# A change to a kernel

A Trainium2 kernel in raw Bass. Each change is traced through the code before it is run; then its result is given, and at the end why.

## The inputs

From the reference program:

~~~python
D_MODEL = 2048
BATCH = 1
SEQ = 256
DEPTH = 2
CHUNK = 64
Q_BLOCK = 128
N_MEM = 256
MAX_OFFSET = 4096
H_A = 4
DK_A = 64
DV_A = 2 * DK_A
H_B = 6
D_B = 128
FORGET_BIAS_CENTRE = 2.0
H_C = 6
Q_LORA = 512
KV_LORA = 256
D_NOPE = 64
D_ROPE = 32
DV_C = 128
ROPE_THETA = 10000.0
D_MIX = H_A * DV_A + H_B * D_B + H_C * DV_C
SPLIT_SIZES = (H_A * 2 * DK_A, H_A * 2 * DK_A, H_A * DV_A,
               H_B * D_B, H_B * D_B, H_B * D_B, H_B,
               Q_LORA, KV_LORA, D_ROPE)
D_IN = 2 * H_A * 2 * DK_A + H_A * DV_A + 3 * H_B * D_B + H_B + Q_LORA + KV_LORA + D_ROPE
N_BUCKETS = 32
MAX_DISTANCE = 512
H_X = 4
D_X = 128
D_FF = 4096
CONV_W = 3
EPS = 1e-6
NEG_INF = -1e30
kernel_name = "hymba_style_diff_fox_mla_streaming_trunk"
_drawn_inputs = setup_inputs
def setup_inputs(seed: int = 0) -> dict:
    key = jax.random.key(seed)
    ks = jax.random.split(key, 22)
    f32 = jnp.float32
    def nrm(k, shape, scale):
        return jax.random.normal(k, shape, f32) * scale
    def gain(k, shape):
        return 1.0 + 0.05 * jax.random.normal(k, shape, f32)
    x = nrm(ks[0], (BATCH, SEQ, D_MODEL), 1.0)
    mem = nrm(ks[1], (BATCH, N_MEM, D_MODEL), 1.0)
    offset = jax.random.randint(ks[2], (BATCH, 1), 0, MAX_OFFSET, dtype=jnp.int32)
    positions = offset + jnp.arange(SEQ, dtype=jnp.int32)[None, :]
    rel_bias = nrm(ks[3], (N_BUCKETS, H_A), 0.5)
    w_in = nrm(ks[4], (DEPTH, D_MODEL, D_IN), D_MODEL ** -0.5)
    b_forget = FORGET_BIAS_CENTRE + 0.5 * jax.random.normal(ks[5], (DEPTH, H_B), f32)
    lam = nrm(ks[6], (DEPTH, 4, DK_A), 0.1)
    q_norm = gain(ks[7], (DEPTH, Q_LORA))
    kv_norm = gain(ks[8], (DEPTH, KV_LORA))
    w_uq = nrm(ks[9], (DEPTH, Q_LORA, H_C * (D_NOPE + D_ROPE)), Q_LORA ** -0.5)
    w_ukv = nrm(ks[10], (DEPTH, KV_LORA, H_C * (D_NOPE + DV_C)), KV_LORA ** -0.5)
    head_norm = gain(ks[11], (DEPTH, D_MIX))
    w_out = nrm(ks[12], (DEPTH, D_MIX, D_MODEL), D_MIX ** -0.5)
    norm_gains = gain(ks[13], (DEPTH, 6, D_MODEL))
    mem_norm = gain(ks[14], (DEPTH, D_MODEL))
    wq_x = nrm(ks[15], (DEPTH, D_MODEL, H_X * D_X), D_MODEL ** -0.5)
    wkv_x = nrm(ks[16], (DEPTH, D_MODEL, 2 * H_X * D_X), D_MODEL ** -0.5)
    wo_x = nrm(ks[17], (DEPTH, H_X * D_X, D_MODEL), (H_X * D_X) ** -0.5)
    w_up = nrm(ks[18], (DEPTH, D_MODEL, 2 * D_FF), D_MODEL ** -0.5)
    conv_w = nrm(ks[19], (DEPTH, CONV_W, 2 * D_FF), CONV_W ** -0.5)
    conv_b = nrm(ks[20], (DEPTH, 2 * D_FF), 0.02)
    w_down = nrm(ks[21], (DEPTH, D_FF, D_MODEL), D_FF ** -0.5)
    return {"x": x, "mem": mem, "positions": positions, "rel_bias": rel_bias,
            "w_in": w_in, "b_forget": b_forget, "lam": lam, "q_norm": q_norm,
            "kv_norm": kv_norm, "w_uq": w_uq, "w_ukv": w_ukv, "head_norm": head_norm,
            "w_out": w_out, "norm_gains": norm_gains, "mem_norm": mem_norm,
            "wq_x": wq_x, "wkv_x": wkv_x, "wo_x": wo_x, "w_up": w_up,
            "conv_w": conv_w, "conv_b": conv_b, "w_down": w_down}
def setup_inputs(seed=0):
    import zlib
    import numpy as np
    out = dict(_drawn_inputs(seed))
    spreads = {}
    factors = {'conv_b': 2.82}
    for name, (base, spread) in spreads.items():
        noise = np.random.default_rng([zlib.crc32(name.encode()), seed]).standard_normal(out[name].shape)
        drawn = base * np.exp(spread * noise) if base else spread * noise
        out[name] = jnp.asarray(drawn.astype(out[name].dtype))
    for name, factor in factors.items():
        out[name] = (out[name] * factor).astype(out[name].dtype)
    return out
~~~

## The kernel

This version passes the check below. Parts that the changes do not touch are left out, as marked.

~~~python
from contextlib import ExitStack
import numpy as np
import concourse.bass as bass
from concourse import mybir
F32 = mybir.dt.float32
F32R = mybir.dt.float32r
BF16 = mybir.dt.bfloat16
I32 = mybir.dt.int32
ALU = mybir.AluOpType
ACT = mybir.ActivationFunctionType
AX = mybir.AxisListType.X
P = 128
D, SEQ, DEPTH = 2048, 256, 2
TB = SEQ // P
KC = D // P
H_A, DK_A, H_B, D_B, H_C = 4, 64, 6, 128, 6
Q_LORA, KV_LORA, D_NOPE, D_ROPE = 512, 256, 64, 32
D_FF, H_X, D_X, CHUNK = 4096, 4, 128, 64
DQ_C = D_NOPE + D_ROPE
# ... lines 20 to 24 left out
PW = 1024
RAW = 8
SPL = 4
# ... lines 28 to 45 left out
P_DOWN = P_UP + 8 * UPG
NPIECES = P_DOWN + 64
SEVEN = [0, 2, 4, 6, 8, 10]
PASS_HEAD, PASS_TAIL = [1, 3], [[14, 15], [12, 14, 15]]
PASS_MID = [[5, 0, 7, 2, 9, 4, 11, 6, 13, 8, 12, 10], [0, 5, 2, 7, 4, 9, 6, 11, 8, 13, 10]]
COMBS = UPG // 2 - 1
DOWN_RAW, DOWN_SPLITS, DOWN_FREED = [], [], []
# ... lines 53 to 73 left out
NSPLITS = P_DOWN + len(DOWN_SPLITS)
# ... lines 75 to 80 left out
G_OUT = len(W_IN_GROUPS)
G_MEMK, G_WQ, G_MEMV, G_WO, G_DOWN, NGROUPS = G_OUT + 4, G_OUT + 6, G_OUT + 8, G_OUT + 9, G_OUT + 13, G_OUT + 17
# ... lines 83 to 111 left out
OUT_BLOCKS = ((0, 3), (3, 5), (5, 7), (7, 8))
# ... lines 113 to 131 left out
    ("y_root", 2, 0), ("upd_tile", 2, 0, 0), ("hi", 2), ("turn", ("h1_0", 0)), ("high", ("h1_0", 0)),
# ... lines 133 to 146 left out
    after = {}
# ... lines 148 to 169 left out
    for i, part in ((0, "squares"), (2 if layer else 3, "rstd"), (4 if layer else 5, "scale"), (5, "rope_k")):
# ... lines 171 to 173 left out
    for i, part in enumerate(("abs", "exp", "one", "ln", "log_f")):
# ... lines 175 to 242 left out
        steps.extend(sorted(after.get(p, []), key=lambda s: s[0] != "evac"))
# ... lines 244 to 298 left out
        self.eng, self.sem, self.n = eng, sem, 0
    def done(self, ins):
        ins.then_inc(self.sem, 1)
        self.n += 1
        self.eng.wait_ge(self.sem, self.n)
def build(nc, stream, x_in, x_t_in, mem_in, mem_t_in, pos_in, consts_in, cols_in, rows_in, lam_in, gains_in, out):
    with ExitStack() as ctx:
        def sem(name):
            return ctx.enter_context(nc.semaphore(name))
# ... lines 308 to 314 left out
        w_hi = sb("w_hi", [P, SPL, PW], 32 * K, F32R)
        w_lo = sb("w_lo", [P, SPL, PW], 48 * K, F32R)
# ... lines 317 to 320 left out
        BIG = 112 * K
# ... lines 322 to 362 left out
        act_t = sb("act_t", [P, 2 * KC, 2, SEQ], BIG, F32R)
        gain_f = sb("gain_f", [P, D], 176 * K)
        comb = sb("comb", [P, 2, 4, 2, P], 80 * K, F32R)
        psum_b = sb("psum_b", [P, 4, 512], 88 * K)
        m1_s = sb("m1_s", [P, 512], 189 * K)
        y_f = sb("y_f", [P, 8, TB, 256], 96 * K)
        SCR = 176 * K
# ... lines 370 to 375 left out
        junk = sb("junk", [P, D], SCR + 8 * K, BF16)
# ... lines 377 to 389 left out
        bias = small("bias", [P, H_A, 384])
# ... lines 391 to 406 left out
        nvar = small("nvar", [P, 32])
        rtmp = small("rtmp", [P, 32])
        rst = small("rst", [P, 32])
# ... lines 410 to 412 left out
        ypart = small("ypart", [P, TB, 3])
        ydev = small("ydev", [P, TB])
# ... lines 415 to 418 left out
        ysq = small("ysq", [P, TB, 4])
# ... lines 420 to 429 left out
        ps = ctx.enter_context(nc.psum_tensor("ps", [P, 8, 512], F32))
# ... lines 431 to 435 left out
        split_free = sem("split_free")
# ... lines 437 to 458 left out
        out_ready = sem("out_ready")
# ... lines 460 to 467 left out
        ydev_ready = sem("ydev_ready")
# ... lines 469 to 518 left out
        dve_step = sem("dve_step")
        pool_step = sem("pool_step")
        edge_ready = sem("edge_ready")
        ind_ready = sem("ind_ready")
        bias_out = sem("bias_out")
        bias_put = sem("bias_put")
        bias_got = sem("bias_got")
        comb_sum = sem("comb_sum")
        comb_hi = sem("comb_hi")
        comb_lo = sem("comb_lo")
        comb_put = sem("comb_put")
        comb_got = [sem(f"comb_got{i}") for i in range(2)]
# ... lines 531 to 536 stand in the diff
        def acc_read(l, g):
            return acc_free[acc_slot(l, g)], (l * NGROUPS + g) // 2 + 2
        def item_read(l, item):
            w = ITEM[(l, item)]
            return bank_free[w % 4], w // 4 + 2
        def item_done(l, item):
            return bank_done, ITEM[(l, item)] + 1
        def x_block(l, k, i):
            return x_ready, l * 24 + (8 + 8 * k + i + 1)
        def last_square(l, k, tb):
            return y_sq, l * 24 + (15 if k == 1 else 23) + tb
        def x_pooled(l, i):
# ... lines 549 to 551 left out
        def last_group(k):
            return G_WO + 3 if k == 1 else G_DOWN + 3
        def pieces_used(l, p):
            return split_free, l * NSPLITS + (SPL + p)
        def raw_done(l, p):
            if p < 0:
                return raw_done(l - 1, NPIECES + p)
            return l * NSPLITS + (p if p < P_DOWN else P_DOWN + DOWN_FREED[p - P_DOWN]) + 1
# ... lines 560 to 567 left out
        def acc(l, g, b):
            return ps[:, 2 * acc_slot(l, g) + b, :]
        def bank(l, item):
            return ps[:, 4 + ITEM[(l, item)] % 4, :]
# ... lines 572 to 596 left out
        def _(sp):
# ... lines 598 to 610 left out
            xs = x_in.rearrange("(t p) d -> p t d", p=P)
            for k in range(4):
                cs = slice(512 * k, 512 * k + 512)
                sp.wait_ge(lo_ready, k + 1)
                sp.dma_start(x[:, :, cs], xs[:, :, cs]).then_inc(x_here[k], 16)
# ... lines 616 to 618 left out
            for l in range(DEPTH):
# ... lines 620 to 625 left out
                with sp.Fori(l * rounds + narrow_rounds, l * rounds + P_DOWN // RAW + 1) as r:
                    for j in range(RAW):
                        sp.wait_ge(lo_ready, r * RAW + (l * (NSPLITS - NPIECES) + j + 1 - RAW))
                        sp.dma_start(raw[:, j, :], stream[r * RAW + j]).then_inc(landed[j], 16)
                def load_comb(n):
                    _, _, j, _, _ = DOWN_SPLITS[SEVEN_AT[n] - P_DOWN]
                    sp.wait_ge(*pieces_used(l, P_DOWN if n < 2 else SEVEN_AT[n - 2] + 4))
# ... lines 633 to 641 left out
            for tb in range(TB):
                for k, (b0, b1) in enumerate(OUT_BLOCKS):
                    sp.wait_ge(out_ready, 4 * tb + k + 1)
# ... lines 645 to 648 left out
        def _(pe):
            pe.sem_inc(split_free, SPL)
# ... lines 651 to 663 left out
            for l in range(DEPTH):
# ... lines 665 to 673 left out
                def take_piece(p):
                    pe.wait_ge(lo_ready, l * NSPLITS + p + 1)
                def nat_mm(g, slot, c0, src, chunks, width, first, last, col=0, woff=0, tbs=range(TB)):
                    hi = w_hi[:, slot, woff:woff + len(chunks) * width].rearrange("p (c n) -> p c n", n=width)
                    lo = w_lo[:, slot, woff:woff + len(chunks) * width].rearrange("p (c n) -> p c n", n=width)
                    for j, c in enumerate(chunks):
                        f, e = first and j == 0, last and j == len(chunks) - 1
                        for tb in tbs:
                            dst = acc(l, g, tb)[:, col:col + width]
                            s_hi = src[:, c, 0, tb * P:(tb + 1) * P]
                            s_lo = src[:, c, 1, tb * P:(tb + 1) * P]
# ... lines 685 to 688 left out
                def t_mm(g, slot, src, chunks, first, last):
                    hi = w_hi[:, slot, :].rearrange("p (c n) -> p c n", n=256)
                    lo = w_lo[:, slot, :].rearrange("p (c n) -> p c n", n=256)
# ... lines 692 to 716 left out
                def w_in_piece(p):
# ... lines 718 to 749 left out
                    mm.then_inc(split_free, 1)
                def up_piece(half, j, p, last_bank=None):
                    take_piece(p)
                    hi = w_hi[:, j % SPL, :].rearrange("p (c n) -> p c n", n=512)
                    lo = w_lo[:, j % SPL, :].rearrange("p (c n) -> p c n", n=512)
# ... lines 755 to 766 left out
                    mm.then_inc(split_free, 1)
                def up_first(p):
                    take_piece(p)
                    hi = w_hi[:, p % SPL, :].rearrange("p (c n) -> p c n", n=512)
                    lo = w_lo[:, p % SPL, :].rearrange("p (c n) -> p c n", n=512)
# ... lines 772 to 783 left out
                    mm.then_inc(split_free, 1)
                def piece(p):
                    if p < P_OUT:
                        w_in_piece(p)
                    elif p < P_MEMK:
# ... lines 789 to 793 left out
                        nat_mm(G_OUT + k, p % SPL, 0, o_t, HEAD_ORDER[2 * j:2 * j + 2], 512, j == 0, j == 7).then_inc(split_free, 1)
                    elif p < P_MEMV:
                        k, j = (p - P_MEMK) // 4, (p - P_MEMK) % 4
                        src, tiles = (m_t, "mem_T") if k < 2 else (h2_t, "h2")
# ... lines 798 to 805 left out
                        t_mm(G_MEMK + k, p % SPL, src, range(4 * j, 4 * j + 4), j == 0, j == 3).then_inc(split_free, 1)
                    elif p < P_WO:
# ... lines 808 to 811 left out
                        if j < 7:
                            nat_mm(G_MEMV, p % SPL, 0, m_t, [2 * j, 2 * j + 1], 512, j == 0, False).then_inc(split_free, 1)
                        else:
                            nat_mm(G_MEMV, p % SPL, 0, m_t, [2 * j, 2 * j + 1], 512, False, True, tbs=(0,)).then_inc(memv_first, 1)
                            nat_mm(G_MEMV, p % SPL, 0, m_t, [2 * j, 2 * j + 1], 512, False, True, tbs=(1,)).then_inc(split_free, 1)
                    elif p < P_UP:
# ... lines 818 to 824 left out
                        nat_mm(G_WO + k, p % SPL, 0, xo_t, [2 * j + 1], 512, False, j == 1, woff=512).then_inc(split_free, 1)
# ... lines 826 to 836 left out
                def wo_tile(j, tb):
# ... lines 838 to 843 left out
                    if tb == 1:
                        mm.then_inc(split_free, 1)
                    elif j == 1:
                        mm.then_inc(wo_first, 1)
                def down_tile(g, p, j, tb):
                    take_piece(p)
                    mm = nat_mm(g, p % SPL, 0, act_t, [2 * j, 2 * j + 1], 512, False, j == 15, tbs=(tb,))
                    if tb == 1:
                        mm.then_inc(split_free, 1)
                    elif j == 15:
                        mm.then_inc(down_first, 1)
# ... lines 855 to 863 left out
                for step in LAYER_STEPS[l]:
# ... lines 865 to 892 left out
                    elif kind == "cq_tile":
# ... lines 894 to 900 left out
                        if tb == 1:
                            mm.then_inc(split_free, 1)
# ... lines 903 to 937 left out
                    elif kind == "XO":
# ... lines 939 to 947 left out
                        for h in range(H_X):
                            b = bank(l, ("XO", h))
                            pe.matmul(b[:, 0:SEQ], vx[:, 1, h * P:(h + 1) * P], px_t[:, h, 1, :],
                                      start=False, stop=True, skip_group_check=True).then_inc(bank_done, 1)
                    elif kind == "latent_T":
                        pe.wait_ge(c_scaled, l + 1)
                        b = take_bank(step)
                        for kk, c in enumerate(LATENT_CHUNKS[step[1]]):
                            src = cq[:, :, c * P:(c + 1) * P] if c < 4 else ckv[:, :, (c - 4) * P:(c - 3) * P]
# ... lines 957 to 973 left out
                    elif kind == "S":
# ... lines 975 to 983 left out
                        for job in jobs_of(step[1]):
                            b = take_bank(("S", job))
                            m = job[1]
                            for tb, (o, nk) in enumerate(((0, P), (P, SEQ))):
                                dst, q = b[:, o:o + nk], slice(tb * P, (tb + 1) * P)
# ... lines 989 to 996 left out
                    elif kind == "T":
                        n = step[1]
                        slot = score_tile_slot(n)
# ... lines 1000 to 1007 left out
                    elif kind == "O":
# ... lines 1009 to 1018 left out
                        mm = pe.matmul(b[:, P:2 * P], p_t[:, 2 * P:3 * P], vh[:, 1, :], start=False, stop=True,
                                       skip_group_check=True)
# ... lines 1021 to 1039 left out
                pe.sem_inc(gate, 1)
                with pe.Fori(0, UPG // 2 - 1) as i:
                    for half in (0, 1):
                        pe.wait_ge(up_free[half], l * (UPG // 2) + i + 2)
                        for j in range(8):
                            up_piece(half, j, i * 16 + (P_UP + 16 + 8 * half + j))
                def product(dst, s_hi, s_lo, slot, woff, first, last):
                    hi, lo = w_hi[:, slot, woff:woff + 512], w_lo[:, slot, woff:woff + 512]
                    pe.matmul(dst, s_hi, hi, start=first, stop=False, skip_group_check=True)
                    pe.matmul(dst, s_hi, lo, start=False, stop=False, skip_group_check=True)
                    return pe.matmul(dst, s_lo, hi, start=False, stop=last, skip_group_check=True)
                def seven_products(s, q, j):
                    n = seven(s)
                    first, last = j == SEVEN[0], j == SEVEN[-1]
                    g0, g1 = G_DOWN + 2 * q, G_DOWN + 2 * q + 1
                    a11, a12, a22 = [[act_t[:, 2 * j + c, part, tb * P:(tb + 1) * P] for part in range(2)]
                                     for c, tb in ((0, 0), (1, 0), (1, 1))]
                    s1, s3, s2, s4 = [[comb[:, n % 2, i, part, :] for part in range(2)] for i in range(4)]
                    take_piece(s)
                    product(ps[:, 4, :], *a11, s % SPL, 0, first, last)
                    product(acc(l, g0, 0), *a12, s % SPL, 512, False, False).then_inc(split_free, 1)
                    take_piece(s + 1)
                    pe.wait_ge(comb_got[n % 2], 16 * (l * len(SEVEN_AT) // 2 + n // 2 + 1))
                    product(acc(l, g1, 0), *s4, (s + 1) % SPL, 0, False, False).then_inc(split_free, 1)
                    take_piece(s + 2)
                    product(ps[:, 5, :], *s1, (s + 2) % SPL, 0, first, last)
                    product(ps[:, 6, :], *s3, (s + 2) % SPL, 512, first, last).then_inc(split_free, 1)
                    take_piece(s + 3)
                    product(ps[:, 7, :], *s2, (s + 3) % SPL, 0, first, last)
                    product(acc(l, g0, 1), *a22, (s + 3) % SPL, 512, False, False).then_inc(split_free, 1)
                pe.wait_ge(up_free[0], l * (UPG // 2) + UPG // 2 + 1)
                for i, (kind, q, j, k, _) in enumerate(DOWN_SPLITS):
# ... lines 1072 to 1075 left out
                        seven_products(s, q, j)
                    if kind != "N":
                        continue
                    if j == PASS_HEAD[0]:
                        take_acc(G_DOWN + k)
                    if q == 1 and j == PASS_TAIL[q][0] and k % 2 == 1:
                        pe.wait_ge(odd_merged, 2 * l + q + 1)
                    if s >= NSPLITS - (2 if l < DEPTH - 1 else len(PASS_TAIL[q])):
                        continue
                    take_piece(s)
                    if q == 0:
                        pe.wait_ge(act_ready, l * UPG + j + 1)
# ... lines 1088 to 1096 stand in the diff
                act.wait_ge(landed[rslot], landed_count)
                act.wait_ge(split_free, piece_count)
                act.activation(w_hi[:, slot, 0:width], raw[:, rslot, 0:width], ACT.Copy).then_inc(hi_ready, 1)
            act.dma_start(consts[:], consts_in).then_inc(first_here, 16)
            def hi_tile(dst, chunks, gains, b):
                for kk, c in enumerate(chunks):
                    kw = {} if gains is None else {"scale": gains[kk]}
                    ins = act.activation(dst[:, c, 0, :], b[:, kk * SEQ:(kk + 1) * SEQ], ACT.Copy, **kw)
                ins.then_inc(tsplit_hi, 1)
            def hi_half(dst, chunks, gains, b, tb):
                for kk, c in enumerate(chunks):
                    ins = act.activation(dst[:, c, 0, tb * P:(tb + 1) * P], b[:, kk * P:(kk + 1) * P], ACT.Copy, scale=gains[kk])
# ... lines 1109 to 1112 left out
            def x_t_chunk(c):
                act.wait_ge(x_t_here[c // 2 if c < 4 else c // 4 + 1], 16)
                act.activation(h_t[:, c, 0, :], x_t[:, c, :], ACT.Copy, scale=tsplit_job(("h1", c // 2), 0)[2][c % 2]).then_inc(x_t_hi, 1)
            for p in range(SPL):
# ... lines 1117 to 1120 left out
                act.wait_ge(split_free, p + 1)
                act.activation(w_hi[:, p, 0:512], raw[:, p, 0:512], ACT.Copy).then_inc(half_hi, 1)
                if p < 2:
                    x_t_chunk(2 * p)
                act.activation(w_hi[:, p, 512:1024], raw[:, p, 512:1024], ACT.Copy).then_inc(hi_ready, 1)
# ... lines 1126 to 1131 left out
            for l in range(DEPTH):
                def split(p):
                    split_hi(p % SPL, p % RAW, raw_landed(l, p)[1], l * NSPLITS + p + 1, piece_width(p))
                def split_down(s):
                    if s >= NSPLITS:
                        split_hi(s % SPL, (s - NSPLITS) % RAW, raw_landed(l + 1, s - NSPLITS)[1], l * NSPLITS + s + 1,
                                 piece_width(s - NSPLITS))
# ... lines 1139 to 1142 left out
                    elif kind == "D":
                        act.wait_ge(*raw_landed(l, P_DOWN + i))
                        act.wait_ge(split_free, l * NSPLITS + s + 1)
                        act.activation(w_hi[:, s % SPL, 0:512], raw[:, i % RAW, 512:1024], ACT.Copy).then_inc(hi_ready, 1)
                    else:
                        n = l * len(SEVEN_AT) + seven(s - 2 if kind == "B" else s - 3)
                        act.wait_ge(b_sums, 3 * n + (1 if kind == "B" else 3))
                        act.wait_ge(split_free, l * NSPLITS + s + 1)
# ... lines 1151 to 1168 left out
                def group_done(g, dyn=0):
                    act.wait_ge(*pieces_used(l, dyn + GROUP_END[g]))
                def x_stats(k, half):
                    if l == 0 and k == 0:
                        act.wait_ge(x_here[2 * half], 16)
                        act.wait_ge(x_here[2 * half + 1], 16)
                    act.wait_ge(x_ready, l * 24 + (4 + 4 * half + 8 * k))
# ... lines 1176 to 1187 left out
                def t_evac_lo(g):
# ... lines 1189 to 1191 left out
                    act.activation(t_lo[:], ps[:, 2 * acc_slot(l, g):2 * acc_slot(l, g) + 2, SEQ:2 * SEQ], ACT.Copy).then_inc(t_lo_ready, 1)
                def y_squares(g, yk, tbs=range(TB)):
# ... lines 1194 to 1200 left out
                    for tb in tbs:
                        if tb == 1:
                            act.wait_ge(y_half, l * 10 + yk + (1 if yk < 7 else 0))
                        act.activation(junk[:, 512 * tb:512 * tb + 512], acc(l, g, tb), ACT.Square,
                                       accum_out=ysq[:, tb, yk % 4:yk % 4 + 1]).then_inc(y_sq, 1)
                def y_square(layer, k, tb):
                    if tb == 1:
                        act.wait_ge(*pieces_used(layer, P_UP if k == 1 else NSPLITS))
                    elif k == 1:
                        act.wait_ge(wo_first, layer + 1)
                    else:
                        act.wait_ge(down_first, layer + 1)
                    act.wait_ge(*last_square(layer, k, -1))
                    act.activation(junk[:, 512 * tb:512 * tb + 512], acc(layer, last_group(k), tb), ACT.Square,
                                   accum_out=ysq[:, tb, 3:4]).then_inc(y_sq, 1)
                    act.wait_ge(*last_square(layer, k, tb))
                    act.wait_ge(ypart_ready, 2 * layer + k)
                    act.activation(ydev[:, tb:tb + 1], ysq[:, tb, 3:4], ACT.Sqrt, scale=1.0 / D,
                                   bias=ypart[:, tb, 1:2]).then_inc(ydev_ready, 1)
# ... lines 1220 to 1224 left out
                for step in LAYER_STEPS[l]:
# ... lines 1226 to 1239 left out
                    elif kind == "evac":
# ... lines 1241 to 1247 left out
                        if gi == G_MEMV:
                            act.wait_ge(rstm_ready, 1)
                            act.wait_ge(memv_first, l + 1)
                            act.activation(vx[:, 0, :], acc(l, gi, 0), ACT.Copy, scale=rst_m[:, 0:1]).then_inc(vx_first, 1)
                            group_done(gi)
                            act.activation(vx[:, 1, :], acc(l, gi, 1), ACT.Copy, scale=rst_m[:, 1:2]).then_inc(acc_free[acc_slot(l, gi)], 1)
# ... lines 1254 to 1266 left out
                        for tb in range(TB):
# ... lines 1268 to 1272 left out
                            elif name.startswith("uq"):
                                half = 288 * int(name[2])
# ... lines 1275 to 1291 left out
                    elif kind == "bias":
                        i = step[1]
                        b = read_bank(step)
                        dst = bias_raw0[:, i, :] if i < 2 else bias_raw1[:, i - 2, :]
                        act.activation(dst, b, ACT.Copy).then_inc(bias_out, 1)
                        act.wait_ge(bias_out, i + 1)
                        act.sem_inc(bank_free[ITEM[(l, step)] % 4], 1)
                    elif kind == "y_scale":
                        tb = step[1]
                        act.wait_ge(root_ready, 2 * l + tb + 1)
                        for i in POOLED:
                            act.activation(y_a[:, i, tb, :], y_a[:, i, tb, :], ACT.Copy, scale=rst[:, tb:tb + 1]).then_inc(y_scaled, 1)
# ... lines 1304 to 1312 left out
                    elif step == ("latent", "squares"):
                        act.wait_ge(*acc_read(l, GROUP["ckv"]))
                        for tb in range(TB):
                            ins = act.activation(junk[:, 1024 + tb * 256:1280 + tb * 256], ckv[:, tb, 0:256], ACT.Square,
                                                 accum_out=ssq[:, 2 + tb:3 + tb])
# ... lines 1318 to 1335 left out
                    elif kind == "osq":
# ... lines 1337 to 1342 left out
                        for tb in range(TB):
                            ins = act.activation(junk_o[:, tb, :], o_nat[:, tb, col * P:(col + 1) * P], ACT.Square,
                                                 accum_out=o_sq[:, tb, col:col + 1])
# ... lines 1346 to 1357 left out
                    elif kind == "load_mem_rows":
                        act.wait_ge(*pieces_used(l, P_OUT))
                        act.dma_start(m_nat[:], mem_in.rearrange("(t p) d -> p t d", p=P)).then_inc(mem_here, 16)
                    elif kind == "mem_T":
                        i = step[1]
                        act.wait_ge(*pieces_used(l, P_OUT))
                        act.wait_ge(mem_sq, 2)
                        act.wait_ge(mem_x_here, l * 16 + 16)
                        dst, chunks, gains = tsplit_job(step, l)
# ... lines 1367 to 1369 left out
                    elif kind == "mem_stats":
# ... lines 1371 to 1375 left out
                        act.activation(junk[:], m_nat[:, tb, :], ACT.Square, accum_out=ssq[:, tb:tb + 1]).then_inc(mem_sq, 1)
                    elif kind == "XS":
# ... lines 1378 to 1380 left out
                        for tb in range(TB):
                            ins = act.activation(px[:, h, tb, :], b[:, tb * SEQ:(tb + 1) * SEQ], ACT.Exp,
                                                 bias=nmax[:, h, tb:tb + 1], scale=float(D_X ** -0.5),
                                                 accum_out=sums[:, h, tb:tb + 1])
# ... lines 1385 to 1395 left out
                    elif step == ("forget", "exp"):
                        act.wait_ge(f_abs, l + 1)
                        act.activation(e_f[:], e_f[:], ACT.Exp, scale=-1.0).then_inc(f_exp, 1)
# ... lines 1399 to 1401 left out
                    elif kind == "S":
                        for job in jobs_of(step[1]):
                            j = JOB[job]
                            act.wait_ge(s_ready, l * len(JOB) + j + 1)
                            for tb, (o, nk) in enumerate(((0, P), (P, SEQ))):
                                ins = act.activation(s_sb[:, j % 3, o:o + nk], s_sb[:, j % 3, o:o + nk], ACT.Exp,
                                                     bias=nmax[:, j % 4, tb:tb + 1], accum_out=sums[:, j % 4, tb:tb + 1])
# ... lines 1409 to 1417 left out
                def up_tail(i, half, j):
                    g = i * 2 + half
                    if j == 0:
                        act.wait_ge(*pieces_used(l, i * 16 + (P_UP + 8 * half + 8)))
                        act.wait_ge(up_free[1 - half], l * (UPG // 2) + i + (1 + half))
                        act.activation(up_u[:], ps[:, 4 * half:4 * half + 4, SEQ:2 * SEQ], ACT.Copy).then_inc(up_lo_ready, 1)
# ... lines 1424 to 1426 left out
                    if j == 5:
                        act.wait_ge(up_mul_ready, l * UPG + g + 2)
                        act.activation(act_t[:, bass.ds(2 * g, 2), 0, :], up_a[:], ACT.Copy).then_inc(up_hi_ready, 1)
# ... lines 1430 to 1447 left out
                for s in range(P_DOWN + SPL, NSPLITS + (2 if l < DEPTH - 1 else 0)):
                    up_tail(UPG // 2 - 1, 1, tail_at(s))
                    split_down(s)
                    if s == P_DOWN + 20:
                        act.wait_ge(act_ready, l * UPG + UPG)
                        act.wait_ge(comb_put, 16 * (l * COMBS + COMBS + 1))
                        act.dma_start(gain_f[:], gains_in[l * 3 + 2].partition_broadcast(P)).then_inc(gain_here, 16)
                        act.activation(lamv[:, 5:6], ident[:, 0:1], ACT.Sqrt)
                    for q in range(2):
                        if s == LAST_SEVEN[q] + 1:
                            act.wait_ge(*pieces_used(l, LAST_SEVEN[q] - 2))
                            if l + q > 0:
                                act.wait_ge(even_merged, 2 * l + q)
                            act.activation(m1_s[:], ps[:, 4, :], ACT.Copy).then_inc(m1_copied, 1)
                    for k in range(3):
                        if s == down_end(k) + SPL - 1 and (k < 2 or l == DEPTH - 1):
                            y_squares(G_DOWN + k, 8 + k)
# ... lines 1465 to 1472 stand in the diff
            def split_lo(slot, rslot, count, width=PW):
                dve.wait_ge(hi_ready, count)
                dve.tensor_tensor(w_lo[:, slot, 0:width], raw[:, rslot, 0:width],
                                  w_hi[:, slot, 0:width].bitcast(F32), ALU.subtract).then_inc(lo_ready, 1)
            dve.sem_inc(up_mul_ready, 1)
            dve.sem_inc(comb_put, 16)
            for s in range(2):
                dve.sem_inc(acc_free[s], 1)
                dve.sem_inc(up_free[s], 1)
            for b in range(4):
                dve.sem_inc(bank_free[b], 1)
            def lo_tile(dst, chunks, gains, b):
                for kk, c in enumerate(chunks):
                    src, hi = b[:, kk * SEQ:(kk + 1) * SEQ], dst[:, c, 0, :].bitcast(F32)
                    if gains is None:
                        ins = dve.tensor_tensor(dst[:, c, 1, :], src, hi, ALU.subtract)
                    else:
                        ins = dve.scalar_tensor_tensor(dst[:, c, 1, :], src, gains[kk], hi, ALU.mult, ALU.subtract)
                return ins
            def lo_half(dst, chunks, gains, b, tb):
                for kk, c in enumerate(chunks):
                    q = slice(tb * P, (tb + 1) * P)
                    ins = dve.scalar_tensor_tensor(dst[:, c, 1, q], b[:, kk * P:(kk + 1) * P], gains[kk],
                                                   dst[:, c, 0, q].bitcast(F32), ALU.mult, ALU.subtract)
# ... lines 1497 to 1501 left out
            for p in range(SPL):
# ... lines 1503 to 1506 left out
                dve.tensor_tensor(w_lo[:, p, 0:512], raw[:, p, 0:512], w_hi[:, p, 0:512].bitcast(F32),
# ... lines 1508 to 1511 left out
                dve.tensor_tensor(w_lo[:, p, 512:1024], raw[:, p, 512:1024], w_hi[:, p, 512:1024].bitcast(F32),
# ... lines 1513 to 1519 left out
            dve.sem_inc(x_ready, 8)
# ... lines 1521 to 1576 left out
            for l in range(DEPTH):
                def split(p):
                    split_lo(p % SPL, p % RAW, l * NSPLITS + p + 1, piece_width(p))
                def split_down(s):
                    if s >= NSPLITS:
                        split_lo(s % SPL, (s - NSPLITS) % RAW, l * NSPLITS + s + 1, piece_width(s - NSPLITS))
                        return
                    kind, q, j, _, i = DOWN_SPLITS[s - P_DOWN]
                    if kind in "NA":
                        split_lo(s % SPL, i % RAW, l * NSPLITS + s + 1)
                    elif kind == "D":
                        dve.wait_ge(hi_ready, l * NSPLITS + s + 1)
                        dve.tensor_tensor(w_lo[:, s % SPL, 0:512], raw[:, i % RAW, 512:1024],
                                          w_hi[:, s % SPL, 0:512].bitcast(F32), ALU.subtract).then_inc(lo_ready, 1)
                    else:
                        c = 0 if kind == "B" else 2
                        dve.wait_ge(hi_ready, l * NSPLITS + s + 1)
                        dve.tensor_tensor(w_lo[:, s % SPL, :], psum_b[:, c:c + 2, :].rearrange("p a n -> p (a n)"),
                                          w_hi[:, s % SPL, :].bitcast(F32), ALU.subtract).then_inc(lo_ready, 1)
                def first_sums(s):
# ... lines 1597 to 1599 left out
                    if n == 0:
                        dve.wait_ge(*pieces_used(l, P_DOWN - 4))
                    else:
                        dve.wait_ge(lo_ready, l * NSPLITS + SEVEN_AT[n - 1] + 4)
                    dve.wait_ge(*raw_landed(l, ra))
                    dve.wait_ge(*raw_landed(l, rb))
                    dve.tensor_tensor(psum_b[:, 0:2, :], raw[:, ra % RAW:rb % RAW + 1, 0:512],
                                      raw[:, rb % RAW, :].rearrange("p (a n) -> p a n", n=512), ALU.add).then_inc(b_sums, 1)
                def other_sums(s):
# ... lines 1609 to 1611 left out
                    dve.tensor_tensor(psum_b[:, 2, :], psum_b[:, 0, :], raw[:, rb, 512:1024], ALU.add).then_inc(b_sums, 1)
                    dve.wait_ge(b_sums, n + 2)
                    dve.tensor_tensor(psum_b[:, 3, :], psum_b[:, 2, :], raw[:, ra, 512:1024], ALU.add).then_inc(b_sums, 1)
                def merge_sums(q):
                    w5, w7, x57 = [psum_b[:, c, :] for c in range(3)]
                    dve.wait_ge(*pieces_used(l, LAST_SEVEN[q] + 1))
                    dve.wait_ge(m1_copied, 2 * l + q + 1)
                    st.done(dve.tensor_tensor(w5, ps[:, 7, :], m1_s[:], ALU.subtract))
                    st.done(dve.tensor_tensor(w7, ps[:, 6, :], w5, ALU.add))
                    st.done(dve.tensor_tensor(w5, ps[:, 5, :], w5, ALU.add))
                    st.done(dve.tensor_tensor(x57, ps[:, 6, :], w5, ALU.add))
                def merge_odd(q):
                    g = G_DOWN + 2 * q + 1
                    if q == 0:
                        dve.wait_ge(*pieces_used(l, GROUP_END[g]))
                    dve.tensor_tensor(acc(l, g, 0), acc(l, g, 0), psum_b[:, 0, :], ALU.add)
                    st.done(dve.tensor_tensor(acc(l, g, 1), acc(l, g, 1), psum_b[:, 2, :], ALU.add))
                    dve.sem_inc(odd_merged, 1)
                def merge_even(q):
                    g = G_DOWN + 2 * q
                    dve.wait_ge(*pieces_used(l, GROUP_END[g]))
                    dve.tensor_tensor(acc(l, g, 0), acc(l, g, 0), m1_s[:], ALU.add)
                    st.done(dve.tensor_tensor(acc(l, g, 1), acc(l, g, 1), psum_b[:, 1, :], ALU.subtract))
                    dve.sem_inc(even_merged, 1)
                def split_dyn(p0, j, i, per):
                    q = p0 + j
                    split_lo(q % SPL, q % RAW, l * NSPLITS + i * per + (q + 1))
                def read_bank(item):
                    dve.wait_ge(*item_done(l, item))
                    return bank(l, item)
                def free_bank(ins, item):
                    ins.then_inc(bank_free[ITEM[(l, item)] % 4], 1)
# ... lines 1644 to 1649 left out
                def t_evac(g, dst, factors):
                    dve.wait_ge(t_lo_ready, l * len(T_GROUPS) + T_GROUPS.index(g) + 1)
                    st.done(dve.tensor_tensor(dst, ps[:, 2 * acc_slot(l, g):2 * acc_slot(l, g) + 2, 0:SEQ], t_lo[:], ALU.add))
                    dve.tensor_tensor(dst, dst, factors[:].unsqueeze(1).to_broadcast([P, 2, SEQ]), ALU.mult).then_inc(
                        acc_free[acc_slot(l, g)], 1)
                def y_gain(g, yk, yt, gt):
                    k = yk % 4
                    dve.wait_ge(gain_here, l * 48 + 16 * (yk // 4 + 1))
                    dve.wait_ge(*pieces_used(l, GROUP_END[g]))
                    for tb in (1, 0):
                        if tb == 0:
                            dve.wait_ge(y_sq, l * 24 + 2 * yk + 1)
                        ins = dve.tensor_tensor(yt[:, 2 * k:2 * k + 2, tb, :],
                                                acc(l, g, tb).rearrange("p (b n) -> p b n", n=256),
# ... lines 1664 to 1668 left out
                    dve.sem_inc(acc_free[acc_slot(l, g)], 1)
                def y_rstd():
                    st.done(dve.tensor_reduce(ysum[:], ysq[:], AX, ALU.add))
                    rsqrt(rst[:, 0:TB], 0, TB, [(ysum[:], D, TB)])
                def y_part(layer, k):
# ... lines 1674 to 1677 left out
                    dve.sem_inc(ypart_ready, 1)
                def y_root(layer, k, tb):
                    c = slice(tb, tb + 1)
                    dve.wait_ge(*last_square(layer, k, tb))
                    dve.tensor_scalar(nvar[:, c], ysq[:, tb, 3:4], -0.5 / D, ypart[:, tb, 2:3], ALU.mult, ALU.add)
                    dve.wait_ge(ydev_ready, layer * 4 + (2 * k + tb - 1))
                    st.done(dve.reciprocal(rst[:, c], ydev[:, c]))
                    st.done(dve.tensor_scalar(rtmp[:, c], rst[:, c], rst[:, c], nvar[:, c], ALU.mult, ALU.mult))
                    st.done(dve.scalar_tensor_tensor(rst[:, c], rtmp[:, c], 1.5, rst[:, c], ALU.add, ALU.mult))
                def x_part(k):
# ... lines 1688 to 1690 left out
                    dve.sem_inc(xpart_ready, 1)
                def x_root(k):
# ... lines 1693 to 1702 left out
                    dve.sem_inc(rstx_ready, 1)
                def y_last(layer, k, tb):
                    yt, gt = (y_a, gain_a) if k == 1 else (y_f, gain_f)
                    dve.wait_ge(*last_square(layer, k, tb))
                    st.done(dve.tensor_tensor(yt[:, 6:8, tb, :], acc(layer, last_group(k), tb).rearrange("p (b n) -> p b n", n=256),
                                              gt[:, 1536:2048].rearrange("p (b n) -> p b n", n=256), ALU.mult))
                def upd_tile(k, tb, i):
# ... lines 1710 to 1713 left out
                    if k == 1 and i == 0:
                        dve.sem_inc(root_ready, 1)
# ... lines 1716 to 1721 left out
                for step in LAYER_STEPS[l]:
# ... lines 1723 to 1738 left out
                    elif kind == "y_last":
                        k, tb = step[1:]
                        y_last(l if k == 1 else l - 1, k, tb)
                        if tb == 1:
                            dve.sem_inc(acc_free[acc_slot(l if k == 1 else l - 1, last_group(k))], 1)
# ... lines 1744 to 1769 left out
                    elif kind == "ind":
                        i = step[1]
                        tb, blk, rows_of, keys = BIAS_ROUNDS[i]
                        if i >= 2:
                            dve.wait_ge(*item_done(l, ("bias", i - 2)))
# ... lines 1775 to 1787 left out
                    elif step == ("trig", 2):
                        turn_rest(1, 0.0)
                        dve.sem_inc(setup_dve, 1)
                    elif step == ("latent", "rstd"):
                        dve.wait_ge(lat_sq, l + 1)
                        rsqrt(rst[:, 0:4], 0, 4, [(ssq[:, 0:2], Q_LORA, 2), (ssq[:, 2:4], KV_LORA, 2)])
                        dve.sem_inc(rst_ready, 1)
# ... lines 1795 to 1811 left out
                    elif kind == "x_rstd":
# ... lines 1813 to 1815 left out
                        dve.sem_inc(rstx_ready, 1)
# ... lines 1817 to 1820 left out
                    elif kind == "mem_rstd":
                        dve.wait_ge(mem_sq, 2)
                        rsqrt(rst_m[:], 8, 8 + TB, [(ssq[:, 0:TB], D, TB)])
                        dve.sem_inc(rstm_ready, 1)
                    elif kind == "y_rstd":
                        y_rstd()
                    elif kind == "upd" and step[1] == 1 and step[2] in POOLED:
                        dve.wait_ge(*x_block(l, 1, step[2] - 1))
                        dve.wait_ge(*x_pooled(l, step[2]))
                        dve.sem_inc(x_ready, 1)
# ... lines 1831 to 1890 left out
                    elif kind == "forget_scan":
# ... lines 1892 to 1895 left out
                        dve.sem_inc(f_summed, 1)
                    elif kind == "S":
                        n = step[1]
                        hk, h = HEAD_SEQ[n]
                        scale = {"A": DK_A, "B": D_B, "C": DQ_C}[hk] ** -0.5
# ... lines 1901 to 1968 left out
                dve.sem_inc(gate, 1)
                def up_split(i, half, j):
                    split_dyn(P_UP + 8 * half + SPL, j, i, 16)
                def up_tail(i, half, j):
                    g = i * 2 + half
                    if j == 0:
                        dve.wait_ge(up_lo_ready, l * UPG + g + 1)
                        dve.tensor_tensor(up_u[:], ps[:, 4 * half:4 * half + 4, 0:SEQ], up_u[:], ALU.add).then_inc(up_sum, 1)
# ... lines 1977 to 1993 left out
                    if j == 6:
                        dve.wait_ge(up_hi_ready, l * UPG + g + 1)
                        dve.tensor_tensor(act_t[:, bass.ds(2 * g, 2), 1, :], up_a[:],
                                          act_t[:, bass.ds(2 * g, 2), 0, :].bitcast(F32), ALU.subtract).then_inc(act_ready, 1)
# ... lines 1998 to 2025 left out
                for s in range(P_DOWN + SPL, NSPLITS + (2 if l < DEPTH - 1 else 0)):
# ... lines 2027 to 2029 left out
                        if s == LAST_SEVEN[q] + SPL - 1:
                            merge_sums(q)
                            if q == 1:
                                merge_odd(q)
                    for k in range(3):
                        if s == down_end(k) + SPL - 1:
                            (merge_odd if k % 2 else merge_even)(k // 2)
                        if s == down_end(k) + SPL - 1 + (k == 2 and l < DEPTH - 1):
                            y_gain(G_DOWN + k, 8 + k, y_f, gain_f)
                    if s + 2 in SEVEN_AT:
                        first_sums(s + 2)
# ... lines 2041 to 2054 stand in the diff
            pool.memset(ident[:], 0.0)
            pool.memset(mask_b[:], 0.0)
            pool.memset(mask_c[:], 0.0).then_inc(pool_step, 1)
            pool.wait_ge(pool_step, 1)
            pool.affine_select(out=ident[:], in_=ident[:], compare_op=ALU.not_equal, fill=1.0, base=0,
                               pattern=[[-1, P]], channel_multiplier=1).then_inc(setup_pool, 1)
            pool.affine_select(out=mask_b[:, 0:P], in_=mask_b[:, 0:P], compare_op=ALU.is_ge, fill=NEG, base=0,
                               pattern=[[-1, P]], channel_multiplier=1).then_inc(pool_step, 1)
            pool.affine_select(out=mask_b[:, P:384], in_=mask_b[:, P:384], compare_op=ALU.is_ge, fill=NEG, base=P,
                               pattern=[[-1, SEQ]], channel_multiplier=1).then_inc(pool_step, 1)
            pool.memset(mask_c[0:CHUNK, CHUNK:P], NEG).then_inc(pool_step, 1)
            pool.memset(mask_c[0:CHUNK, 384 - CHUNK:384], NEG).then_inc(pool_step, 1)
            pool.wait_ge(pool_step, 5)
            pool.sem_inc(setup_pool, 1)
# ... lines 2069 to 2075 left out
            for g in range(4):
                q = slice(32 * g, 32 * g + 32)
                pool.dma_start(bias[q, :, 0:P], bias_hbm0[4 * g:4 * g + 4].rearrange("h s (x k) -> (s x) h k", k=P)).then_inc(bias_got, 16)
                pool.dma_start(bias[q, :, P:384], bias_hbm1[4 * g:4 * g + 4].rearrange("h s (x k) -> (s x) h k", k=SEQ)).then_inc(bias_got, 16)
            pool.wait_ge(bias_got, 128)
            pool.memset(bias[0:CHUNK, :, CHUNK:P], NEG).then_inc(pool_step, 1)
            pool.memset(bias[0:CHUNK, :, 384 - CHUNK:384], NEG).then_inc(pool_step, 1)
            pool.wait_ge(pool_step, 7)
            pool.sem_inc(bias_done, 1)
            for l in range(DEPTH):
                pool.wait_ge(par_here, l * 48 + 48)
                pool.sem_inc(gate, 1)
                def factor_row(n, src, dst, here):
                    pool.dma_start(r_hbm[n].rearrange("(t p) -> p t", p=P), src[:], allow_slow_non_contiguous=True).then_inc(r_put, 16)
                    pool.wait_ge(r_put, 16 * (n + 1))
                    pool.dma_start(dst[:], r_hbm[n].partition_broadcast(P)).then_inc(here, 16)
# ... lines 2092 to 2115 left out
                with pool.Fori(0, UPG // 2) as i:
                    for half in range(2):
# ... lines 2118 to 2121 left out
                        pool.wait_ge(up_free[half], l * (UPG // 2) + i + 2)
                        pool.sem_inc(gate, 1)
# ... lines 2124 to 2241 left out
~~~

## The check

Each version is built for the chip and then run in the instruction-level simulator with its race detector on. The run must end, and the outputs must be finite and agree with the reference within bounds. A version can fail by a data race, a semaphore race, a deadlock, NaN or inf, wrong values, a read of memory that it has not written, or a refusal by the build. The simulator fills memory that was never written with NaN and refuses most reads of bytes that still belong to an earlier tile.

## Change 1, to the kernel above

~~~diff
--- before.py
+++ after.py
@@ -531,6 +531,9 @@
         b_sums = sem("b_sums")
         m1_copied = sem("m1_copied")
         odd_merged = sem("odd_merged")
+        down_half = sem("down_half")
+        end_half = sem("end_half")
+        end_part = sem("end_part")
         even_merged = sem("even_merged")
         def acc_slot(l, g):
             return (l * NGROUPS + g) % 2
@@ -1088,9 +1091,22 @@
                     nat_mm(G_DOWN + k, s % SPL, 0, act_t, [2 * j, 2 * j + 1], 512, j == PASS_HEAD[0],
                            j == PASS_TAIL[q][-1]).then_inc(split_free, 1)
                 if l == DEPTH - 1:
-                    for tb in range(TB):
+                    for i, j in enumerate(PASS_TAIL[1]):
+                        down_tile(G_DOWN + 3, NSPLITS - len(PASS_TAIL[1]) + i, j, 0)
+                    for half in range(2):
+                        dst = acc(l, G_DOWN + 3, 1)[:, 256 * half:256 * half + 256]
                         for i, j in enumerate(PASS_TAIL[1]):
-                            down_tile(G_DOWN + 3, NSPLITS - len(PASS_TAIL[1]) + i, j, tb)
+                            slot, last = (NSPLITS - len(PASS_TAIL[1]) + i) % SPL, j == PASS_TAIL[1][-1]
+                            for c in range(2):
+                                s_hi, s_lo = [act_t[:, 2 * j + c, part, P:2 * P] for part in range(2)]
+                                hi, lo = [w[:, slot, 512 * c + 256 * half:512 * c + 256 * half + 256] for w in (w_hi, w_lo)]
+                                pe.matmul(dst, s_hi, hi, start=False, stop=False, skip_group_check=True)
+                                pe.matmul(dst, s_hi, lo, start=False, stop=False, skip_group_check=True)
+                                mm = pe.matmul(dst, s_lo, hi, start=False, stop=last and c == 1, skip_group_check=True)
+                            if half == 1:
+                                mm.then_inc(split_free, 1)
+                            elif last:
+                                mm.then_inc(down_half, 1)
         @block.scalar
         def _(act):
             def split_hi(slot, rslot, landed_count, piece_count, width=PW):
@@ -1465,8 +1481,16 @@
                     if s >= NSPLITS:
                         y_squares(G_DOWN + 2, 10, (s - NSPLITS,))
                 if l == DEPTH - 1:
-                    for tb in range(TB):
-                        y_square(l, 2, tb)
+                    y_square(l, 2, 0)
+                    act.wait_ge(down_half, 1)
+                    act.activation(junk[:, 512:768], acc(l, G_DOWN + 3, 1)[:, 0:256], ACT.Square,
+                                   accum_out=ysq[:, 1, 3:4]).then_inc(end_half, 1)
+                    act.wait_ge(*pieces_used(l, NSPLITS))
+                    act.wait_ge(end_part, 1)
+                    act.activation(junk[:, 768:1024], acc(l, G_DOWN + 3, 1)[:, 256:512], ACT.Square,
+                                   accum_out=ysq[:, 1, 2:3]).then_inc(end_half, 1)
+                    act.wait_ge(end_half, 2)
+                    act.activation(ydev[:, 1:2], ysq[:, 1, 2:3], ACT.Sqrt, scale=1.0 / D, bias=ypart[:, 1, 1:2]).then_inc(ydev_ready, 1)
         @block.vector
         def _(dve):
             st = Steps(dve, dve_step)
@@ -2041,14 +2065,39 @@
                     if s + 1 in SEVEN_AT:
                         other_sums(s + 1)
                 if l == DEPTH - 1:
+                    def last_update(tb, b0, b1):
+                        xs = x[:, tb, 256 * b0:256 * b1].rearrange("p (b n) -> p b n", n=256)
+                        dve.scalar_tensor_tensor(xs, y_f[:, b0:b1, tb, :], rst[:, tb:tb + 1], xs,
+                                                 ALU.mult, ALU.add).then_inc(out_ready, 1)
+                    def last_gain(b):
+                        c = 256 * (b - 6)
+                        return dve.tensor_tensor(y_f[:, b, 1, :], acc(l, G_DOWN + 3, 1)[:, c:c + 256],
+                                                 gain_f[:, 256 * b:256 * b + 256], ALU.mult)
                     y_part(l, 2)
-                    for tb in range(TB):
-                        y_last(l, 2, tb)
-                        y_root(l, 2, tb)
-                        for b0, b1 in OUT_BLOCKS:
-                            xs = x[:, tb, 256 * b0:256 * b1].rearrange("p (b n) -> p b n", n=256)
-                            dve.scalar_tensor_tensor(xs, y_f[:, b0:b1, tb, :], rst[:, tb:tb + 1], xs,
-                                                     ALU.mult, ALU.add).then_inc(out_ready, 1)
+                    y_last(l, 2, 0)
+                    y_root(l, 2, 0)
+                    for b0, b1 in OUT_BLOCKS[:2]:
+                        last_update(0, b0, b1)
+                    dve.wait_ge(end_half, 1)
+                    p0, p1, p2 = [ypart[:, 1, c:c + 1] for c in range(3)]
+                    dve.scalar_tensor_tensor(p2, ysq[:, 1, 3:4], -0.5 / D, p2, ALU.mult, ALU.add)
+                    st.done(dve.scalar_tensor_tensor(p1, ysq[:, 1, 3:4], 1.0 / D, p1, ALU.mult, ALU.add))
+                    dve.sem_inc(end_part, 1)
+                    for b0, b1 in OUT_BLOCKS[2:]:
+                        last_update(0, b0, b1)
+                    st.done(last_gain(6))
+                    c = slice(1, 2)
+                    dve.wait_ge(end_half, 2)
+                    dve.scalar_tensor_tensor(nvar[:, c], ysq[:, 1, 2:3], -0.5 / D, p2, ALU.mult, ALU.add)
+                    dve.wait_ge(ydev_ready, 4 * l + 4)
+                    st.done(dve.reciprocal(rst[:, c], ydev[:, c]))
+                    st.done(dve.tensor_scalar(rtmp[:, c], rst[:, c], rst[:, c], nvar[:, c], ALU.mult, ALU.mult))
+                    st.done(dve.scalar_tensor_tensor(rst[:, c], rtmp[:, c], 1.5, rst[:, c], ALU.add, ALU.mult))
+                    for b0, b1 in OUT_BLOCKS[:3]:
+                        last_update(1, b0, b1)
+                        if b0 == 0:
+                            st.done(last_gain(7))
+                    last_update(1, *OUT_BLOCKS[3])
         @block.gpsimd
         def _(pool):
             pool.memset(z_w[:], 0.0).then_inc(zeros_ready, 1)
~~~

### Trace

1. The diff, hunk by hunk.
 - Names: adds semaphores `down_half`, `end_half`, `end_part`.
 - PE tail of the last layer: the token tile 0 pieces stay as `down_tile(..., 0)`. Tile 1 is cut into two column halves of `acc(l, G_DOWN + 3, 1)`, each over pieces j = 12, 14, 15. `down_half` rises after half 0 and `split_free` rises during half 1.
 - ACT tail: `y_square(l, 2, 0)` stays. The tile 1 square becomes two squares, of columns 0:256 and 256:512, into `ysq[:, 1, 3:4]` and `ysq[:, 1, 2:3]`, with `end_half`, `end_part` and `ydev_ready`.
 - DVE tail: `y_last` and `y_root` for tile 1 are written out, with in-place updates of `ypart[:, 1, 1:3]`, two `last_gain` calls and interleaved `last_update` calls.

2. PE piece counts. `PASS_TAIL[1]` is [12, 14, 15], so the pieces are NSPLITS-3, -2 and -1. Tile 0 calls `down_tile`, whose `take_piece(p)` waits `lo_ready` for each piece. Tile 1 has no `take_piece`; could it read unsplit weights? The same slots were taken for tile 0 earlier on the same queue, and they are not released until the tile 1 increments. For each j, `if half == 1: mm.then_inc(split_free, 1)` fires once after c = 1, which gives three increments, as `down_tile` with `tb == 1` gave. The final total matches `pieces_used(l, NSPLITS)`. Closed.

3. PE operands. For c = 0, half = 0 the weights are columns 0:256; for c = 1, half = 1 they are 768:1024. `nat_mm` views the slot as (c n) with n = 512, so chunk 2j + c starts at 512c, and the slices agree. The stationary slice is `act_t[:, 2 * j + c, part, P:2 * P]`, which is tile 1. All have `start=False`, so has_written bits from the group's first matmul keep accumulating. Each half receives 3 pieces x 2 chunks x 3 products = 18 matmuls. The arithmetic is that of the old form.

4. Which PSUM bank do the halves occupy? `acc` returns `ps[:, 2 * acc_slot(l, g) + b, :]` and `ps` is [P, 8, 512] F32. One index of dim 1 is 512 x 4 = 2048 bytes, one bank. `dst` for half 0 is bytes 0 to 1023 of bank 2*slot + 1, and half 1 is bytes 1024 to 2047 of that same bank. Both cover all 128 partitions, so all four quadrants.

5. What does PE do when `down_half` reaches 1? The increment sits on the last matmul of half 0 (j = 15, c = 1). The next PE instruction is the first half 1 matmul (j = 12, c = 0), with no wait in front of it: the loop contains no `wait_ge` at all. Eighteen 256-column matmuls into bank 2*slot + 1 follow.

6. What does ACT do at that moment? It runs `act.wait_ge(down_half, 1)` and then `act.activation(junk[:, 512:768], acc(l, G_DOWN + 3, 1)[:, 0:256], ACT.Square, ...)`. This reads columns 0:256 of bank 2*slot + 1. Is anything ordering it against the half 1 matmuls? The wait on `pieces_used(l, NSPLITS)` comes only after this read. PE waits for nothing from ACT. The bytes are disjoint, but bank and quadrants are the same. The Trainium skill's PSUM page says a TensorE write and a ScalarE read in one bank and quadrant at once raise a collision even on disjoint columns, and that guarding must be by bank and quadrant. This suspicion is not closed; the pair is unordered by construction, since overlapping the square with half 1 is what the split does.

7. Could ACT always be late enough? Before it stand `y_square(l, 2, 0)`'s Square of bank 2*slot, a wait for `last_square`, and a small Sqrt. These need `down_first`, which rises before half 0 starts. Some time may pass, but time is no ordering, and a late ACT removes no pair from the unordered set. The old code made tile 1 wait `pieces_used(layer, NSPLITS)`, so PE had finished the bank before the read.

8. DVE against ACT in the same bank. DVE runs `dve.sem_inc(end_part, 1)`, two `last_update` calls, then `st.done(last_gain(6))`, which reads columns 0:256 of bank 2*slot + 1. ACT, after `end_part` and `pieces_used`, squares columns 256:512 of it. DVE's `dve.wait_ge(end_half, 2)` comes after `last_gain(6)`. Nothing orders the two reads, and the cited page includes reads against reads of two engines. `last_gain(6)` also has no wait for PE's half 1; it follows `end_half` 1 only. A second and a third unordered pair, then. `last_gain(7)` comes after `end_half` 2, and that increment follows both ACT reads and all PE writes; that one is ordered.

9. DVE statistics. Does ACT overwrite `ysq[:, 1, 2:3]` before `y_part` consumed the old partial? ACT's write waits `end_part`, which DVE raises after `y_part(l, 2)` in its program. `y_part`'s inner lines are left out, but it ends in `ypart_ready` and later DVE steps use `st.done` waits. The p2 update has no own increment; the p1 update behind it in the same queue has `st.done`, and p2 is read much later. `ysq[:, 1, 3:4]` is written once, before `end_half` 1.

10. The totals: p1 gains S0/D, then Sqrt(S1/D + p1) is the same sum as before; nvar is -0.5/D*S1 + p2, also the same. `ydev_ready` wait is 4l + 4 = 8 for l = 1; the old form gave 4 + (4 + 1 - 1) = 8. The value agrees.

11. Deadlock and output order. `end_half` 1 needs `down_half`; `end_part` needs `end_half` 1; `end_half` 2 needs `end_part` and PE completion. No cycle. `out_ready` rises in the order tile 0 blocks 0 to 3, tile 1 blocks 0 to 3, as SP's `4 * tb + k + 1` expects. Block (5, 7) of tile 1 reads y_f block 6 after `last_gain(6)`, and (7, 8) after `last_gain(7)`, both completed by `st.done`.

12. Weighing. Values, counts and termination hold up. The halves share one 2 KiB bank, and PE writes half 1 while ACT may read half 0 with no semaphore between them. That is met first; the DVE reads of steps 8 come behind it. The forecast is a PSUM bank conflict reported by the race detector.

Verdict before the run: it fails with a data race (chance of passing: 5 in 100).

### Result

The version failed with a data race.

~~~text
PsumBankConflict: PSUM bank conflict (core 0): Activation READ(ps) and the earlier PE WRITE(ps) both use PSUM bank 3, partitions 0-31, and nothing orders them: the earlier instruction is PE instruction #10430 and engine Activation is only synchronized with PE instructions through #10412.
Prior Instruction I-9735 :  PE Matmult out=[dt.float32@ps_set+1792:[[4096, 128], [1, 256]]] in=[dt.float32r@w_hi_50_set+3840:[[4096, 128], [1, 256]], dt.float32r@act_t_96_set+16256:[[16384, 128], [1, 128]]] start_tensor_calc=False stop_tensor_calc=True tile_size=(128, 128) tile_position=(0, 0)  update:S[split_free]++1
Current Instruction I-12903 : ACT Activation wait:S[down_half]>=1 out=[dt.bfloat16@junk_108_set+512:[[2048, 128], [1, 256]], dt.float32@ysq_143_set+7:[[8, 128], [1, 1]]] in=[dt.float32@ps_set+1536:[[4096, 128], [1, 256]], 0, 1, 0] func=ActivationFunctionType.Square  update:S[end_half]++1
~~~

## Why change 1 failed

Another version passed the same check. Against the failing version:

~~~diff
--- before.py
+++ after.py
@@ -1094,7 +1094,7 @@
                     for i, j in enumerate(PASS_TAIL[1]):
                         down_tile(G_DOWN + 3, NSPLITS - len(PASS_TAIL[1]) + i, j, 0)
                     for half in range(2):
-                        dst = acc(l, G_DOWN + 3, 1)[:, 256 * half:256 * half + 256]
+                        dst = (acc(l, G_DOWN + 3, 1) if half == 0 else ps[:, 5, :])[:, 0:256]
                         for i, j in enumerate(PASS_TAIL[1]):
                             slot, last = (NSPLITS - len(PASS_TAIL[1]) + i) % SPL, j == PASS_TAIL[1][-1]
                             for c in range(2):
@@ -1487,7 +1487,7 @@
                                    accum_out=ysq[:, 1, 3:4]).then_inc(end_half, 1)
                     act.wait_ge(*pieces_used(l, NSPLITS))
                     act.wait_ge(end_part, 1)
-                    act.activation(junk[:, 768:1024], acc(l, G_DOWN + 3, 1)[:, 256:512], ACT.Square,
+                    act.activation(junk[:, 768:1024], ps[:, 5, 0:256], ACT.Square,
                                    accum_out=ysq[:, 1, 2:3]).then_inc(end_half, 1)
                     act.wait_ge(end_half, 2)
                     act.activation(ydev[:, 1:2], ysq[:, 1, 2:3], ACT.Sqrt, scale=1.0 / D, bias=ypart[:, 1, 1:2]).then_inc(ydev_ready, 1)
@@ -1649,7 +1649,11 @@
                     if q == 0:
                         dve.wait_ge(*pieces_used(l, GROUP_END[g]))
                     dve.tensor_tensor(acc(l, g, 0), acc(l, g, 0), psum_b[:, 0, :], ALU.add)
-                    st.done(dve.tensor_tensor(acc(l, g, 1), acc(l, g, 1), psum_b[:, 2, :], ALU.add))
+                    if q == 1 and l == DEPTH - 1:
+                        dve.tensor_tensor(ps[:, 5, 0:256], acc(l, g, 1)[:, 256:512], psum_b[:, 2, 256:512], ALU.add)
+                        st.done(dve.tensor_tensor(acc(l, g, 1)[:, 0:256], acc(l, g, 1)[:, 0:256], psum_b[:, 2, 0:256], ALU.add))
+                    else:
+                        st.done(dve.tensor_tensor(acc(l, g, 1), acc(l, g, 1), psum_b[:, 2, :], ALU.add))
                     dve.sem_inc(odd_merged, 1)
                 def merge_even(q):
                     g = G_DOWN + 2 * q
@@ -2070,8 +2074,8 @@
                         dve.scalar_tensor_tensor(xs, y_f[:, b0:b1, tb, :], rst[:, tb:tb + 1], xs,
                                                  ALU.mult, ALU.add).then_inc(out_ready, 1)
                     def last_gain(b):
-                        c = 256 * (b - 6)
-                        return dve.tensor_tensor(y_f[:, b, 1, :], acc(l, G_DOWN + 3, 1)[:, c:c + 256],
+                        src = acc(l, G_DOWN + 3, 1) if b == 6 else ps[:, 5, :]
+                        return dve.tensor_tensor(y_f[:, b, 1, :], src[:, 0:256],
                                                  gain_f[:, 256 * b:256 * b + 256], ALU.mult)
                     y_part(l, 2)
                     y_last(l, 2, 0)
~~~

`pe.matmul(dst, ...)` and ACT's first tile 1 square share one PSUM bank. The failing `dst` takes 256-column halves of `acc(l, G_DOWN + 3, 1)`. The message places ACT's read at `ps_set+1536`, 3 x 512, the start of bank 3, and PE's write at `ps_set+1792`, 256 columns further in that bank.

`down_half` rises on the last half 0 matmul, #10412. PE then issues 18 half 1 matmuls without a wait, up to #10430. ACT waits only for `down_half` and reads half 0. Its `pieces_used(l, NSPLITS)` wait comes after that read. The deciding rule, in the message and on the Trainium skill's PSUM page, is that two engines must be ordered per bank and quadrant, even on disjoint columns.

The repair accumulates half 1 in `ps[:, 5, :]`. `merge_odd` seeds it there from `acc(l, g, 1)[:, 256:512]` plus `psum_b`, before `odd_merged`, and both ACT's second square and `last_gain(7)` read it there. Bank 5's has_written bits were set by `product(ps[:, 5, :], ...)`, so the later matmuls add to the seed. This cures the fault, since the two halves no longer share a bank. A chip would be exposed too: that page measured TensorE writes against ScalarE reads as `PSUM_COLLISION` with wrong read data. This kernel on a chip is not run.

The trace in hindsight. Step 6 decided it, with the bank arithmetic of step 4 and the missing PE wait of step 5. The recounted 18 matmuls match #10430 minus #10412. The result settles the doubt of step 7: lateness of ACT orders nothing. The further pairs of step 8, `last_gain(6)` against PE's half 1 and against ACT's second square, were not reported, as the first conflict ended the run. The passing version has neither, because `last_gain(6)` stays in bank 3 while the other two use bank 5. Step 9 rested in part on the left-out inner lines of `y_part`, and so does the equality in step 10.

To carry over. When a matmul group is split by columns so that another engine can read the finished part while TensorE writes the rest, check that the two parts lie in different PSUM banks, or that the read waits for the last write to that bank.
